# A change to a kernel

A Trainium2 kernel in raw Bass for eight cores. Each change is traced through the code before it is run; then its result is given, and at the end why.

## The inputs

From the reference program:

~~~python
D_MODEL = 1024
BATCH = 8
SEQ = 4096
DEPTH = 2
D_MIX = D_MODEL
D_A = D_MIX // 2
D_B = D_MIX - D_A
GROUP_DIM = 64
K_A = 3
K_B = 31
N_MEM = 256
N_XHEADS = 4
XHEAD_DIM = D_MODEL // N_XHEADS
D_FF = 4 * D_MODEL
D_IN = 3 * D_A + 2 * D_B
EPS = 1e-6
kernel_name = "hybrid_shortconv_conformer_memxattn"
def setup_inputs(seed: int = 0) -> dict:
    key = jax.random.key(seed)
    ks = jax.random.split(key, 20)
    f32 = jnp.float32
    def nrm(k, shape, scale):
        return jax.random.normal(k, shape, f32) * scale
    def gain(k, shape):
        return 1.0 + 0.02 * jax.random.normal(k, shape, f32)
    res_scale = (2.0 * DEPTH) ** -0.5
    return {
        "x": nrm(ks[0], (BATCH, SEQ, D_MODEL), 1.0),
        "mem": nrm(ks[1], (BATCH, N_MEM, D_MODEL), 1.0),
        "norm_mix_g": gain(ks[2], (DEPTH, D_MODEL)),
        "w_in": nrm(ks[3], (DEPTH, D_MODEL, D_IN), D_MODEL ** -0.5),
        "conv_a_w": nrm(ks[4], (DEPTH, K_A, D_A), K_A ** -0.5),
        "conv_b_w": nrm(ks[5], (DEPTH, K_B, D_B), K_B ** -0.5),
        "conv_b_bias": nrm(ks[6], (DEPTH, D_B), 0.02),
        "ln_b_g": gain(ks[7], (DEPTH, D_B)),
        "ln_b_b": nrm(ks[8], (DEPTH, D_B), 0.02),
        "w_out": nrm(ks[9], (DEPTH, D_MIX, D_MODEL), D_MIX ** -0.5 * res_scale),
        "norm_x_g": gain(ks[10], (DEPTH, D_MODEL)),
        "norm_mem_g": gain(ks[11], (DEPTH, D_MODEL)),
        "w_q": nrm(ks[12], (DEPTH, D_MODEL, D_MODEL), D_MODEL ** -0.5),
        "w_kv": nrm(ks[13], (DEPTH, D_MODEL, 2 * D_MODEL), D_MODEL ** -0.5),
        "w_xo": nrm(ks[14], (DEPTH, D_MODEL, D_MODEL), D_MODEL ** -0.5 * res_scale),
        "norm_ffn_g": gain(ks[15], (DEPTH, D_MODEL)),
        "w_up": nrm(ks[16], (DEPTH, D_MODEL, D_FF), D_MODEL ** -0.5),
        "w_down": nrm(ks[17], (DEPTH, D_FF, D_MODEL), D_FF ** -0.5 * res_scale),
        "final_g": gain(ks[18], (D_MODEL,)),
    }
~~~

## The kernel

This version passes the check below. Parts that the changes do not touch are left out, as marked.

~~~python
from contextlib import ExitStack
import numpy as np
import concourse.bass as bass
import concourse.mybir as mybir
from concourse.bass_utils import run_bass_kernel_spmd
F32 = mybir.dt.float32
BF16 = mybir.dt.bfloat16
ALU = mybir.AluOpType
AF = mybir.ActivationFunctionType
AX = mybir.AxisListType
D = 1024
SEQ = 4096
NB = 8
NMEM = 256
DEPTH = 2
T = 512
NS = 2
TT = NS * T
# ... lines 19 to 21 left out
PH = 4
TAU = T // PH
CW = NS * TAU
CH = 128 // PH
NG = 4 * PH
NM = (KB - 1 + PH - 1) // PH + 1
HM = NM - 1
GC = 2
RING = 10
SLOT = GC * NM * 128
C_G, C_V, C_C, C_H, C_B = 0, 2, 4, 6, 8
# ... lines 33 to 42 left out
W_VW = 12
NWB_L = 16
V_MIX, V_X, V_FFN, V_MEM, V_CA = 0, 8, 16, 24, 32
V_CBB = 44
V_LNG = V_CBB + NG
V_LNB = V_LNG + NG
NV_L = V_LNB + NG
V_FINAL = DEPTH * NV_L
V_EPS = V_FINAL + 8
V_EPSQ = V_FINAL + 9
NV = V_FINAL + 10
class Buf:
# ... lines 55 to 58 left out
        self.full = w if dt == F32 else w.bitcast(BF16)
    def c(self, j, a=0, b=None):
        b = self.stride if b is None else b
        return self.full[:, j * self.stride + a:j * self.stride + b]
    def r3(self, j0, j1, a=0, b=None):
        b = self.stride if b is None else b
        w = self.full[:, j0 * self.stride:j1 * self.stride]
        return w.rearrange("p (c t) -> p c t", t=self.stride)[:, :, a:b]
# ... lines 67 to 69 left out
    def hit(self, *key):
        self.n += self.step
        assert self.at.setdefault(key, self.n) == self.n, key
        return self.sem
# ... lines 74 to 84 left out
    def wait_ge(self, sig, *key):
        if not self.live:
            return
        v = sig.at[key]
        if self.seen.get(sig.sem.name, 0) < v:
            self.seen[sig.sem.name] = v
            self.e.wait_ge(sig.sem, v)
def load_order(ntiles, nlayers):
    def kv(l, hd):
        return [("f", l * NW_L + C_K + hd), ("f", l * NW_L + C_VP + hd)]
    def prod(l, hd):
        return [("f", l * NW_L + C_QT + hd), ("f", l * NW_L + C_XO + hd), ("s", (l, "A", hd)), ("s", (l, "W", hd))]
    seq = []
# ... lines 98 to 111 stand in the diff
        for cc in range(8):
            seq += [("f", w + C_UP + 2 * cc), ("f", w + C_UP + 2 * cc + 1)]
            if n == 0 and nlayers > 1:
                seq += prod(1, cc // 2) if cc % 2 else kv(1, cc // 2)
        seq += [("f", w + C_DN + i) for i in range(16)]
    return seq
# ... lines 118 to 130 left out
def build_nc(ntiles=SEQ // TT, nlayers=DEPTH):
# ... lines 132 to 134 left out
    wts = nc.dram_tensor("wts", [DEPTH * NW_L, 128, 2048], F32, kind="ExternalInput").ap()
    vecs = nc.dram_tensor("vecs", [128, NV], F32, kind="ExternalInput").ap()
    bands = nc.dram_tensor("bands", [DEPTH * 8, 128, SLOT], F32, kind="ExternalInput").ap()
    cst = nc.dram_tensor("cst", [128, 256], F32, kind="ExternalInput").ap()
    outT = nc.dram_tensor("outT", [D, SEQ], F32, kind="ExternalOutput").ap()
    wbf = nc.dram_tensor("wbf", [DEPTH * 8, 128, SLOT], BF16, kind="Internal").ap()
    waq = nc.dram_tensor("waq", [DEPTH * 2, 128, 4096], BF16, kind="Internal").ap()
    wvw = nc.dram_tensor("wvw", [DEPTH, 128, 8192], BF16, kind="Internal").ap()
# ... lines 143 to 146 left out
    seq = load_order(ntiles, nlayers)
    ATT = attend_order()
    with ExitStack() as es:
        ARENA_BYTES = 212800
        arena = es.enter_context(nc.sbuf_tensor("arena", [128, ARENA_BYTES // 4], F32))[:, :]
        psums = [es.enter_context(nc.psum_tensor(f"ps{i}", [128, 512], F32))[:, :] for i in range(8)]
# ... lines 153 to 166 left out
        bones = alloc(128, BF16, 128)
        identb = alloc(128, BF16, 128)
        gluh = [alloc(NG * HM, BF16, HM) for _ in range(DEPTH)]
# ... lines 170 to 174 left out
        tmps = [alloc(T, F32) for _ in range(6)]
# ... lines 176 to 180 left out
        RB = [alloc(T, F32) for _ in range(NS)]
# ... lines 182 to 186 left out
        glc = alloc(NG * (HM + CW), BF16, HM + CW)
        cb = alloc(NG * CW, F32, CW)
        chb = [alloc(PH * (TAU + 1), F32, TAU + 1) for _ in range(3)]
        cva = [alloc(T, F32, TAU) for _ in range(8)]
# ... lines 191 to 194 left out
        ln_sb, ln_qb = alloc(2 * CW, BF16, CW), alloc(2 * CW, BF16, CW)
        ln_m, ln_v = alloc(CW, F32, CW), alloc(CW, F32, CW)
        assert off[0] <= glc.off
        yb = Buf(arena, glc.off, NG * CW, BF16, CW)
# ... lines 199 to 210 left out
        full = signal("full")
        xg0, mn, ini = signal("xg0"), signal("mn"), signal("ini")
        gr, glud, cr, chv, cvt = (signal(x) for x in ("gr", "glud", "cr", "chv", "cvt"))
        gh, lad, lnm, lnc, ya = (signal(x) for x in ("gh", "lad", "lnm", "lnc", "ya"))
        res, ac, mx, nb, ri, pnd = (signal(x) for x in ("res", "ac", "mx", "nb", "ri", "pnd"))
        trd, hidd, dsc, fin, fed = (signal(x) for x in ("trd", "hidd", "dsc", "fin", "fed"))
        gate, tap, cbv, cbq, lnr, ybd = (signal(x) for x in ("gate", "tap", "cbv", "cbq", "lnr", "ybd"))
        xgd, sqd, rr, px, tra, rel, fea = (signal(x) for x in ("xgd", "sqd", "rr", "px", "tra", "rel", "fea"))
        gra, hin, hout, cvr, pnp = (signal(x) for x in ("gra", "hin", "hout", "cvr", "pnp"))
# ... lines 220 to 229 left out
        bank_of, freed = Table(), Table()
        gate_tile, chb_of, soft_tmp, relu_tmp, sq_of = Table(), Table(), Table(), Table(), Table()
# ... lines 232 to 238 left out
        def vcol(c):
            return vec.full[:, c:c + 1]
        def phased(b, k, s):
            return b.full[:, k * TT:(k + 1) * TT].rearrange("p (q s t) -> p q s t", q=PH, s=NS)[:, :, s, :]
        def p4(ap):
            return ap.rearrange("p (q t) -> p q t", q=PH)
# ... lines 245 to 249 left out
        for p, key in enumerate(seq):
# ... lines 251 to 263 left out
        def pe_program(q):
            e = q.e
            rot, ring, last = [0], [0], {}
            def bank(key, b=None):
                if b is None:
                    b = rot[0] % 7
                    rot[0] += 1
                if b in last:
                    q.wait_ge(released[last[b][0]], *last[b])
                last[b] = key
                bank_of[key] = b
                return psums[b]
# ... lines 276 to 288 left out
            def group(key, p, jj, rhs, ready):
# ... lines 290 to 292 left out
                for k in range(8):
                    ready(k)
                    ins = e.matmul(ps, lhsT=w3[:, k, jj * 128:(jj + 1) * 128], rhs=rhs(k), start=(k == 0), stop=(k == 7))
                ins.then_inc(full.hit(*key), 1)
            def in_group(kind, n, p, jj, s, j, stage="O"):
                group((kind, n, s, j), p, jj, lambda k: part(xg, k, s), lambda k: wait_xg(n, stage, s, k))
            def chan(n, stage, s, src):
# ... lines 300 to 302 left out
                e.matmul(ps, lhsT=ones.full, rhs=src.full, start=True, stop=True).then_inc(full.hit(*key), 1)
# ... lines 304 to 308 left out
            def gates(n, jp):
                l = n % nlayers
                sg, sv = take("f", l * NW_L + C_G + jp), take("f", l * NW_L + C_V + jp)
                for s in range(NS):
                    for jj in range(2):
                        in_group("G", n, sg, jj, s, 2 * jp + jj)
                        if jp == 0 and jj == 0:
                            if n == 0:
                                chan_next(n, s)
                            elif l > 0 and s == 1:
                                chan(n, "mix", 1, accb[1])
                            elif l == 0 and s == 1:
                                chan(n - 1, "fin", 1, accb[1])
                    for jj in range(2):
                        in_group("V", n, sv, jj, s, 2 * jp + jj)
                free((sg, sv), ("V", n, 1, 2 * jp + 1))
            def taps(n, jp):
                l = n % nlayers
                sc, sh = take("f", l * NW_L + C_C + jp), take("f", l * NW_L + C_H + jp)
                for s in range(NS):
# ... lines 329 to 334 stand in the diff
                for cc in range(8):
                    p = take("c" if n < nlayers else "b", (l * 8 if n < nlayers else l * NWB_L + W_CONV) + cc)
                    key = ("cv", n, cc)
                    ps = bank(key)
                    q.wait_ge(loaded(p), p)
                    for gg in range(GC):
# ... lines 341 to 343 left out
                        q.wait_ge(gh, n, 0)
                        g0 = g * glc.stride
                        for m in range(NM):
                            ins = e.matmul(ps[:, gg * CW:(gg + 1) * CW],
                                           lhsT=slots[p % RING].full[:, (gg * NM + m) * 128:(gg * NM + m + 1) * 128],
# ... lines 349 to 369 stand in the diff
                for w, which in ((C_K, 0), (C_VP, 1)):
                    p = take("f", l * NW_L + w + hd)
                    key = ("K", l, hd, which)
                    ps = bank(key)
                    q.wait_ge(loaded(p), p)
                    w3 = wk(p, 256)
                    for eb in range(2):
                        for k in range(8):
                            q.wait_ge(mn, l, k)
                            ins = e.matmul(ps[:, eb * 256:eb * 256 + 256], lhsT=w3[:, k, eb * 128:(eb + 1) * 128],
                                           rhs=memn[l].c(k), start=(k == 0), stop=(k == 7))
                    ins.then_inc(full.hit(*key), 1)
                    free((p,), key)
            def prod(l, hd):
# ... lines 384 to 386 left out
                for dp in range(4):
# ... lines 388 to 391 left out
                    for dd in range(2):
                        db = dp * 2 + dd
                        for eb in range(2):
                            ins = e.matmul(ps[:, dd * 256:dd * 256 + 256], lhsT=w3[:, eb, db * 128:(db + 1) * 128],
                                           rhs=b.c(eb), start=(eb == 0), stop=(eb == 1))
                    ins.then_inc(full.hit(*key), 1)
# ... lines 398 to 400 left out
                for mc in range(2):
                    for dh in range(2):
# ... lines 403 to 406 left out
                        for eb in range(2):
                            ins = e.matmul(ps, lhsT=b.full[:, 512 + eb * 256 + mc * 128:512 + eb * 256 + (mc + 1) * 128],
# ... lines 409 to 419 left out
            def attend(n):
# ... lines 421 to 433 left out
                def score(s, i):
# ... lines 435 to 438 left out
                    for k in range(8):
# ... lines 440 to 442 left out
                        ins = e.matmul(ps, lhsT=xg.full[:, k * TT + t0:k * TT + t0 + 128], rhs=wk(p, 512)[:, k % 4, :],
# ... lines 444 to 453 left out
                def turn(s, i):
# ... lines 455 to 457 left out
                    P = pn[soft_tile(s, i)]
# ... lines 459 to 469 left out
                for kh in range(2):
                    for m in range(6):
# ... lines 472 to 474 left out
                        for k in range(4 * kh, 4 * kh + 4):
                            y_ready(0, k)
                            ins = e.matmul(pss[m], lhsT=w3[:, k, (m % 2) * 128:(m % 2 + 1) * 128], rhs=phased(ycat, k, 0),
# ... lines 478 to 512 left out
            def down(n):
                l = n % nlayers
                last_layer = l == nlayers - 1
                for m in range(8):
                    w = [take("f", l * NW_L + C_DN + 2 * m + i) for i in range(2)]
                    for s in range(NS):
# ... lines 519 to 522 left out
                        for k in range(32):
# ... lines 524 to 531 left out
                            ins = e.matmul(ps, lhsT=wk(p, 128)[:, k % 16, :], rhs=part(hid, k, s), start=(k == 0), stop=(k == 31))
                        ins.then_inc(full.hit(*key), 1)
                    free(w, ("D", n, 1, m))
            def mem_norm():
                key = ("M",)
                ps = bank(key, 7)
                for c in range(8):
                    q.wait_ge(sqd, "M", c)
                    ins = e.matmul(ps[:, 0:NMEM], lhsT=ones.full, rhs=sqs[c // 2].full[:, (c % 2) * NMEM:(c % 2 + 1) * NMEM],
                                   start=(c == 0), stop=(c == 7))
                ins.then_inc(full.hit(*key), 1)
# ... lines 543 to 556 stand in the diff
                down(n)
            chan(NP - 1, "fin", 1, accb[1])
        def act_program(q):
            e = q.e
            tnext, snext = [0], [0]
            tlast, slast = {}, {}
            touched = [0]
            def touch(func):
                c = 1 + touched[0] % 15
                touched[0] += 1
                e.activation(out=dummy.full[:, c:c + 1], in_=dummy.full[:, 0:1], func=func)
            def tmp(sigs, key):
                b = tnext[0] % 6
                tnext[0] += 1
                if b in tlast:
                    for sig, k in tlast[b]:
                        q.wait_ge(sig, *k)
                tlast[b] = [(sig, key) for sig in sigs]
                return b
            def square(n, stage, s, m, src, first):
                if m == 0:
                    e.activation(out=first.full, in_=src, func=AF.Square).then_inc(sqd.hit(n, stage, s, m), 1)
# ... lines 579 to 584 left out
                e.activation(out=sqs[b].full, in_=src, func=AF.Square).then_inc(sqd.hit(n, stage, s, m), 1)
                sq_of[(n, stage, s, m)] = b
            def chan(key, r1, r2):
# ... lines 588 to 590 left out
                e.activation(out=base.full, in_=ps, func=AF.Ln, scale=1.0 / D, bias=vcol(V_EPS)).then_inc(rr.hit("ln", *key), 1)
# ... lines 592 to 596 left out
                if r1 is not None:
# ... lines 598 to 600 left out
                    e.activation(out=r1.full, in_=base.full, func=AF.Exp, scale=-0.5).then_inc(rr.hit(*key), 1)
            def use_next(n, c, s):
                src = xst[c % 2].c(s)
                q.wait_ge(xs[c % 2], n + 1, c)
                square(n, "N", s, c, src, RA[s])
                q.wait_ge(full, "U", n, 1, 31)
                e.activation(out=part(xg, c, s), in_=src, func=AF.Copy, scale=vcol(V_MIX + c)).then_inc(xgd.hit(n + 1, "O", s, c), 1)
            def gates(n, jp):
                l = n % nlayers
                for s in range(NS):
                    if jp == 0:
                        if n == 0 or (l > 0 and s == 1):
                            chan(("R", n, "mix", s), RA[s], RB[s])
                        elif l == 0 and s == 1:
                            chan(("R", n - 1, "fin", s), RC[s], None)
                    for jj in range(2):
                        key = ("G", n, s, 2 * jp + jj)
# ... lines 618 to 638 stand in the diff
                    ps = psums[bank_of[key]]
                    for gg in range(GC):
                        g = GC * cc + gg
                        i_ = e.activation(out=cb.c(g), in_=ps[:, gg * CW:(gg + 1) * CW], func=AF.Identity, bias=vcol(vb + V_CBB + g))
                    i_.then_inc(cbv.hit(*key), 1)
                    q.wait_ge(cbv, *key)
                    sq = ln_q
                    if cc:
                        convsq[(n, cc)] = tmp((lad,), (n, cc, 1))
                        sq = tmps[convsq[(n, cc)]]
                    e.activation(out=sq.full, in_=cb.full[:, GC * cc * CW:GC * (cc + 1) * CW], func=AF.Square).then_inc(cbq.hit(n, cc), 1)
            def norm(n):
                q.wait_ge(lnm, n, 3)
                e.activation(out=ln_v.full, in_=ln_v.full, func=AF.Ln, scale=1.0, bias=vcol(V_EPS)).then_inc(lnr.hit(n, 0), 1)
# ... lines 653 to 666 stand in the diff
                        prod(l, hd - 1)
                prod(l, 3)
            def prod(l, hd):
                slot_free(q, place_of[("s", (l, "A", hd))][0])
                for dp in (0, 2):
                    key = ("Qa", l, hd, dp)
                    q.wait_ge(full, *key)
                    o, i_ = fold_q(l, hd, dp)
                    e.activation(out=o, in_=i_, func=AF.Copy).then_inc(fea.hit(*key), 1)
                slot_free(q, place_of[("s", (l, "W", hd))][0])
                for mc in range(2):
                    key = ("Va", l, hd, mc)
                    q.wait_ge(full, *key)
                    o, i_ = fold_v(l, hd, mc, 0)
                    e.activation(out=o, in_=i_, func=AF.Copy).then_inc(fea.hit(*key), 1)
            def resid(n, stage, s, m, gcol, nxt):
                q.wait_ge(res, stage, n, s, m)
                hm = h[s].c(m)
                if gcol is not None:
                    e.activation(out=part(xg, m, s), in_=hm, func=AF.Copy, scale=vcol(gcol + m)).then_inc(xgd.hit(*nxt, s, m), 1)
                square(n, stage, s, m, hm, acc[s])
            def attend(n):
                l = n % nlayers
                vb = l * NV_L
                for m in range(8):
                    resid(n, "O", 0, m, vb + V_X, (n, "S"))
                for kind, s, i in ATT:
                    if kind == "O":
                        resid(n, "O", s, i, vb + V_X, (n, "S"))
                    elif kind == "S":
                        if i == 0:
                            key = ("R", n, "tok", s)
                            q.wait_ge(full, *key)
                            e.activation(out=rtok[s].full, in_=psums[7][:, 0:4], func=AF.Ln, scale=256.0 / D,
                                         bias=vcol(V_EPSQ)).then_inc(rr.hit("ln", *key), 1)
# ... lines 702 to 710 left out
                        for hh in range(2):
                            i_ = e.activation(out=t.full[:, hh * NMEM:(hh + 1) * NMEM], in_=ps[:, hh * NMEM:(hh + 1) * NMEM], func=AF.Exp,
                                              scale=rtok[s].c(i % 4), bias=b.c(2 + hh), accum_out=b.c(4 + hh))
# ... lines 714 to 753 left out
            q.wait_ge(ini, "dummy")
            for i in (1, 3):
                e.dma_start(out=h[0].r3(2 * i, 2 * i + 2), in_=xT3[:, 2 * i:2 * i + 2, 0:T]).then_inc(xa[i].hit(0), 16)
# ... lines 757 to 760 left out
            for n in range(NP):
                if n == 0:
                    chan(("R", 0, "mix", 0), RA[0], RB[0])
                    for jj in range(2):
                        key = ("G", n, 0, jj)
                        q.wait_ge(gr, *key)
                        t = tmps[gate_tile[key]].full
# ... lines 768 to 771 left out
                    chan(("R", 0, "mix", 1), RA[1], RB[1])
                    for jj in range(2):
                        key = ("G", n, 1, jj)
                        q.wait_ge(gr, *key)
                        t = tmps[gate_tile[key]].full
                        e.activation(out=t, in_=t, func=AF.Sigmoid).then_inc(gate.hit(*key), 1)
                    for c in range(8):
                        q.wait_ge(mld[c // 4], 0)
                        if c % 2 == 0:
# ... lines 781 to 803 stand in the diff
                down(n)
            chan(("R", NP - 1, "fin", 1), RC[1], None)
        def fold_q(l, hd, dp):
            ps = psums[bank_of[("Qd" if dp % 2 else "Qa", l, hd, dp)]]
            return slots[place_of[("s", (l, "A", hd))][0] % RING].full[:, dp * 512:(dp + 1) * 512], ps
        def fold_v(l, hd, mc, dh):
            ps = psums[bank_of[("Vd" if dh else "Va", l, hd, mc)]]
            o = slots[place_of[("s", (l, "W", hd))][0] % RING].full[:, dh * 1024:(dh + 1) * 1024]
            return o.rearrange("p (i r) -> p i r", r=512)[:, :, mc * 256:(mc + 1) * 256], ps.rearrange("p (i c) -> p i c", c=256)
        def dve_program(q):
# ... lines 814 to 816 left out
            chnext = [0]
            chlast = {}
            def tmp(sig, key):
                b = tnext[0] % 6
                tnext[0] += 1
                if b in tlast:
                    q.wait_ge(tlast[b][0], *tlast[b][1])
                tlast[b] = (sig, key)
                return b
# ... lines 826 to 839 left out
            def gate_in(n, s, j):
# ... lines 841 to 845 left out
                e.tensor_tensor(out=tmps[b].full, in0=psums[bank_of[key]], in1=RA[s].full, op=ALU.mult).then_inc(gr.hit(*key), 1)
            def gate_out(n, s, j):
# ... lines 848 to 850 left out
                e.tensor_tensor(out=phased(glu, j, s), in0=p4(psums[bank_of[key]]), in1=p4(tmps[gate_tile[("G", n, s, j)]].full),
                                op=ALU.mult).then_inc(glud.hit(*key), 1)
            def final(n, s, c):
                q.wait_ge(rr, "R", n, "fin", s)
                e.scalar_tensor_tensor(out=h[s].c(c), in0=h[s].c(c), scalar=vcol(V_FINAL + c), in1=RC[s].full, op0=ALU.mult,
                                       op1=ALU.mult).then_inc(fin.hit(n, s, c), 1)
            def gates(n, jp):
                for s in range(NS):
                    for jj in range(2):
                        gate_in(n, s, 2 * jp + jj)
                    for jj in range(2):
                        gate_out(n, s, 2 * jp + jj)
                        if jp == 0 and n and n % nlayers == 0:
                            for c in range(4 * jj, 4 * jj + 4):
                                final(n - 1, s, c)
                    if jp == 0 and s == 0 and n and n % nlayers:
                        add_square(n - 1, "D", 1, 7)
            def taps2(n, s, j):
                l = n % nlayers
                cv, c = cva[s * 4 + j], chb[chb_of[(n, s, j)]]
                q.wait_ge(tap, n, s, j)
                q.wait_ge(chv, "H", n, s, j)
                q.wait_ge(hin, n, s, j)
                for i, (k, lag) in enumerate(((1, 1), (0, 2))):
                    w = vcol(l * NV_L + V_CA + 4 * k + j)
                    if i:
                        q.wait_ge(cvt, n, s, j, 0)
                        q.wait_ge(cvt, n, s, j, 1)
                    hi, lo = cv.r3(lag, PH), cv.r3(0, lag)
                    e.scalar_tensor_tensor(out=hi, in0=c.r3(0, PH - lag, 1, TAU + 1), scalar=w, in1=hi, op0=ALU.mult,
# ... lines 881 to 910 stand in the diff
                q.wait_ge(cbv, "cv", n, cc)
                pair = cb.full[:, GC * cc * CW:GC * (cc + 1) * CW]
                if cc > 1:
                    q.wait_ge(lad, n, cc - 1, 0)
                e.tensor_tensor(out=(ln_sb if cc == 7 else ln_s).full, in0=cb.full[:, 0:2 * CW] if cc == 1 else ln_s.full, in1=pair,
                                op=ALU.add).then_inc(lad.hit(n, cc, 0), 1)
                q.wait_ge(cbq, n, cc)
                if cc > 1:
                    q.wait_ge(lad, n, cc - 1, 1)
                e.tensor_tensor(out=(ln_qb if cc == 7 else ln_q).full, in0=ln_q.full, in1=tmps[convsq[(n, cc)]].full,
                                op=ALU.add).then_inc(lad.hit(n, cc, 1), 1)
            def conv(n):
                for i in range(PH):
# ... lines 924 to 927 left out
                e.tensor_copy(out=gluh[n % nlayers].r3(0, NG), in_=glc.r3(0, NG, CW, CW + HM)).then_inc(gh.hit(n, 1), 1)
            def norm_stats(n):
# ... lines 930 to 932 left out
                e.tensor_scalar(out=ln_m.full, in0=ps[:, 0:CW], scalar1=1.0 / 512, scalar2=None, op0=ALU.mult).then_inc(lnm.hit(n, 0), 1)
                q.wait_ge(lnm, n, 0)
                e.tensor_tensor(out=ln_v.full, in0=ln_m.full, in1=ln_m.full, op=ALU.mult).then_inc(lnm.hit(n, 1), 1)
# ... lines 936 to 940 left out
            def norm_row(b, s):
                return b.full[:, s * TAU:(s + 1) * TAU].unsqueeze(1).to_broadcast([128, NG // 4, TAU])
            def centre(n, s, a):
                blk = cb.r3(NG // 4 * a, NG // 4 * (a + 1), s * TAU, (s + 1) * TAU)
                e.tensor_tensor(out=blk, in0=blk, in1=norm_row(ln_m, s), op=ALU.subtract).then_inc(lnc.hit(n, s, a, 0), 1)
            def scale(n, s, a):
                blk = cb.r3(NG // 4 * a, NG // 4 * (a + 1), s * TAU, (s + 1) * TAU)
                q.wait_ge(lnr, n, 1)
                q.wait_ge(lnc, n, s, a, 0)
                e.tensor_tensor(out=blk, in0=blk, in1=norm_row(ln_v, s), op=ALU.mult).then_inc(lnc.hit(n, s, a, 1), 1)
            def gate_b(n):
                def b_out(s, j):
                    key = ("B", n, s, j)
                    q.wait_ge(full, *key)
# ... lines 955 to 984 stand in the diff
                    key = ("K", l, hd, which)
                    q.wait_ge(full, *key)
                    if l:
                        q.wait_ge(ac, 0, "X", 1, 7)
                    e.tensor_copy(out=kvt[hd % 2].full[:, which * 512:which * 512 + 512], in_=psums[bank_of[key]]).then_inc(fed.hit(*key), 1)
            def prod(l, hd):
                slot_free(q, place_of[("s", (l, "A", hd))][0])
                for dp in (1, 3):
                    key = ("Qd", l, hd, dp)
                    q.wait_ge(full, *key)
                    o, i_ = fold_q(l, hd, dp)
                    e.tensor_copy(out=o, in_=i_).then_inc(fed.hit(*key), 1)
                slot_free(q, place_of[("s", (l, "W", hd))][0])
                for mc in range(2):
                    key = ("Vd", l, hd, mc)
                    q.wait_ge(full, *key)
                    o, i_ = fold_v(l, hd, mc, 1)
                    e.tensor_copy(out=o, in_=i_).then_inc(fed.hit(*key), 1)
# ... lines 1003 to 1008 left out
            def resid(n, stage, s, m):
# ... lines 1010 to 1014 left out
                e.tensor_tensor(out=hm, in0=hm, in1=psums[bank_of[key]], op=ALU.add).then_inc(res.hit(*key), 1)
# ... lines 1016 to 1064 left out
            def down(n):
# ... lines 1066 to 1068 left out
                prev = None
                for d in range(16):
# ... lines 1071 to 1076 left out
                    prev = (m, s)
# ... lines 1078 to 1082 left out
                    e.tensor_tensor(out=t, in0=psums[bank_of[key]], in1=RC[s].full, op=ALU.mult).then_inc(dsc.hit(*key), 1)
# ... lines 1084 to 1087 left out
            e.memset(ones.full, 1.0).then_inc(ini.hit("ones"), 1)
            e.memset(dummy.full, 1.0).then_inc(ini.hit("dummy"), 1)
            for l in range(DEPTH):
                e.memset(gluh[l].full, 0.0).then_inc(ini.hit("gluh", l), 1)
                e.memset(chh[l].full, 0.0).then_inc(ini.hit("chh", l), 1)
# ... lines 1093 to 1095 left out
            for n in range(NP):
                if n == 0:
# ... lines 1098 to 1101 left out
                    for c in range(8):
                        xg_first(1, c)
                        add_square(-1, "N", 1, c)
                    gate_in(0, 1, 0)
# ... lines 1106 to 1112 stand in the diff
                    q.wait_ge(rr, "M")
                    for l in range(nlayers):
                        for c in range(8):
                            e.scalar_tensor_tensor(out=memn[l].c(c), in0=memf[c // 4].c(c % 4), scalar=vcol(l * NV_L + V_MEM + c),
# ... lines 1117 to 1126 stand in the diff
                gate_b(n)
                attend(n)
                up(n)
                down(n)
            for s in range(NS):
# ... lines 1132 to 1140 left out
        def fill(q, at, upto, mine):
            while at[0] < min(upto, len(seq)):
# ... lines 1143 to 1153 left out
                if kind == "b":
                    l, i = cid // NWB_L, cid % NWB_L
                    if i < W_AQ:
                        m, src = SLOT, wbf[l * 8 + i]
                        q.wait_ge(stored("c", l * 8 + i), "c", l * 8 + i)
                    elif i < W_VW:
                        hp, kh = (i - W_AQ) // 2, (i - W_AQ) % 2
                        m, src = 2048, waq[l * 2 + hp][:, kh * 2048:(kh + 1) * 2048]
                        for hd in range(2 * hp, 2 * hp + 2):
                            q.wait_ge(stored("s", (l, "A", hd)), "s", (l, "A", hd))
                    else:
                        m, src = 2048, wvw[l][:, (i - W_VW) * 2048:(i - W_VW + 1) * 2048]
# ... lines 1166 to 1168 left out
                else:
                    m, src = (SLOT, bands[cid]) if kind == "c" else (2048, wts[cid])
                    q.e.dma_start(out=slot.full[:, 0:m], in_=src).then_inc(ldp[p % RING].hit(p), 16)
        def store(q, kind, cid):
# ... lines 1173 to 1176 left out
            if kind == "c":
                out, src = wbf[cid], slot
            elif cid[1] == "A":
                l, hd = cid[0], cid[2]
                out = waq[l * 2 + hd // 2].rearrange("p (k c) -> p k c", c=512)[:, :, (hd % 2) * 256:(hd % 2 + 1) * 256]
                src = slot[:, 0:2048].rearrange("p (k c) -> p k c", c=256)
            else:
                l, hd = cid[0], cid[2]
                out = wvw[l].rearrange("p (i r) -> p i r", r=2048)[:, :, hd * 512:(hd + 1) * 512]
                src = slot[:, 0:2048].rearrange("p (i r) -> p i r", r=512)
            q.e.dma_start(out=out, in_=src).then_inc(st[i % 4].hit(kind, cid), 16)
        def layout_in(q, n, half):
            for a in range(PH):
# ... lines 1190 to 1192 left out
                for z in range(PH // 2):
                    qq = PH // 2 * half + z
                    i_ = glu.full[a * CH:(a + 1) * CH, :].rearrange("p (j q t) -> p j q t", j=4, q=PH)[:, :, qq, :]
                    o = glc.full[qq * CH:(qq + 1) * CH, 4 * a * glc.stride:(4 * a + 4) * glc.stride]
                    o = o.rearrange("p (g t) -> p g t", t=glc.stride)[:, :, HM:HM + CW]
                    ins = q.e.dma_start(out=o, in_=i_)
# ... lines 1199 to 1214 left out
        def pool_program(q):
            e = q.e
            at = [0]
            def upto(n, c, kind="f"):
                fill(q, at, place(n, c, kind) + 1 + RING, "f")
            def gates(n, jp):
                for s in range(NS):
                    for jj in range(2):
                        key = ("G", n, s, 2 * jp + jj)
                        q.wait_ge(gate, *key)
                        t = tmps[gate_tile[key]].full
                        e.tensor_tensor(out=t, in0=t, in1=RA[s].full, op=ALU.mult).then_inc(gra.hit(*key), 1)
                upto(n, C_V + jp)
            def taps2(n, s, j):
                q.wait_ge(cvt, n, s, j, 3)
                e.tensor_tensor(out=cva[s * 4 + j].full, in0=cva[s * 4 + j].full, in1=RA[s].full, op=ALU.mult).then_inc(cvr.hit(n, s, j), 1)
            def taps(n, jp):
                l = n % nlayers
                prev = None
                for s in range(NS):
                    for jj in range(2):
                        j = 2 * jp + jj
                        c = chb[chb_of[(n, s, j)]]
                        hh = chh[l].full[:, 2 * j:2 * j + 2].unsqueeze(2)
                        q.wait_ge(cr, "C", n, s, j)
                        if s:
                            q.wait_ge(hout, n, 0, j)
                        elif n >= nlayers:
                            q.wait_ge(hout, n - nlayers, 1, j)
                        else:
                            q.wait_ge(ini, "chh", l)
                        e.tensor_copy(out=c.r3(PH - 2, PH, 0, 1), in_=hh).then_inc(hin.hit(n, s, j), 1)
                        q.wait_ge(chv, "H", n, s, j)
                        q.wait_ge(hin, n, s, j)
                        e.tensor_copy(out=hh, in_=c.r3(PH - 2, PH, TAU, TAU + 1)).then_inc(hout.hit(n, s, j), 1)
                        if prev is not None:
                            taps2(*prev)
                        prev = (n, s, j)
                taps2(*prev)
                upto(n, C_H + jp)
            def attend(n):
                def late(kind, s, i):
                    if kind == "S":
# ... lines 1258 to 1260 left out
                        e.tensor_scalar(out=P.c(tb, NMEM, 2 * NMEM), in0=tmps[soft_tmp[("S", n, s, i)]].full[:, NMEM:2 * NMEM],
                                        scalar1=b.full[:, 7:8], scalar2=None, op0=ALU.mult).then_inc(pnp.hit(n, s, i), 1)
                behind = [None, None]
                for kind, s, i in ATT:
# ... lines 1265 to 1270 left out
                    elif kind == "S" and s == 1 and i % 4 == 3:
                        upto(n, W_AQ + 2 * (i // 4) + 1, "b")
                late(*behind[0])
                late(*behind[1])
                upto(n, W_VW + 3, "b")
# ... lines 1276 to 1283 left out
                    kv(l, hd)
                    if hd > 0:
                        prod(l, hd - 1)
                prod(l, 3)
# ... lines 1288 to 1301 stand in the diff
                    layout_out(q, n, s, 1)
                attend(n)
                for cc in range(8):
                    upto(n, C_UP + 2 * cc + 1)
# ... lines 1306 to 1310 left out
                for m in range(8):
                    upto(n, C_DN + 2 * m + 1)
        def sp_program(q):
            e = q.e
            at = [0]
            def upto(n, c, kind="f"):
                fill(q, at, place(n, c, kind) + 1 + RING, "b")
# ... lines 1318 to 1323 left out
            def put(n, s):
                t0 = n // nlayers * TT + s * T
                for i in range(4):
                    q.wait_ge(fin, n, s, 2 * i + 1)
                    e.dma_start(out=outT3[:, 2 * i:2 * i + 2, t0:t0 + T], in_=h[s].r3(2 * i, 2 * i + 2)).then_inc(od[s * 4 + i].hit(n), 16)
            def get(n, s, i):
                t0 = n // nlayers * TT + s * T
                q.wait_ge(od[s * 4 + i], n - 1)
                e.dma_start(out=h[s].r3(2 * i, 2 * i + 2), in_=xT3[:, 2 * i:2 * i + 2, t0:t0 + T]).then_inc(xa[s * 4 + i].hit(n // nlayers), 16)
# ... lines 1333 to 1340 left out
            for s in range(NS):
                for i in range(4):
# ... lines 1343 to 1346 left out
                    e.dma_start(out=h[s].r3(2 * i, 2 * i + 2), in_=xT3[:, 2 * i:2 * i + 2, s * T:(s + 1) * T]).then_inc(xa[s * 4 + i].hit(0), 16)
            e.dma_start(out=cstf.full, in_=cst).then_inc(cld.hit(0), 16)
            for i in range(2):
                e.dma_start(out=memf[i].r3(0, 4), in_=memT3[:, 4 * i:4 * i + 4, :]).then_inc(mld[i].hit(0), 16)
            for n in range(NP):
                l, ti = n % nlayers, n // nlayers
                if l == 0 and n:
                    put(n - 1, 0)
# ... lines 1355 to 1364 stand in the diff
                for cc in range(8):
                    if ti == 0:
                        p = place(n, cc, "b")
                        q.wait_ge(ldp[p % RING], p)
                        store(q, "c", l * 8 + cc)
                    else:
                        upto(n, W_CONV + cc, "b")
# ... lines 1372 to 1377 stand in the diff
                upto(n, C_OUT + 3)
                for i in range(2):
                    upto(n, W_AQ + 2 * i + 1, "b")
                upto(n, W_VW + 3, "b")
                for cc in range(8):
                    upto(n, C_UP + 2 * cc + 1)
# ... lines 1384 to 1388 left out
                for m in range(8):
                    upto(n, C_DN + 2 * m + 1)
            n = NP - 1
            for s in range(NS):
# ... lines 1393 to 1493 left out
~~~

## The check

Each version is built for the chip and then run in the instruction-level simulator with its race detector on. The run must end, and the outputs must be finite and agree with the reference within bounds. A version can fail by a data race, a semaphore race, a deadlock, NaN or inf, wrong values, a read of memory that it has not written, or a refusal by the build. The simulator fills memory that was never written with NaN and refuses most reads of bytes that still belong to an earlier tile. The race detector takes semaphore waits and drains, with what follows from them, as order. Queue order serves between TensorE's matmuls and transposes, except in the row-tile case below; on another engine it does not order a compute instruction's write after an earlier compute instruction's read, whatever the distance. It also counts as data races, when nothing orders them, two engines on one PSUM bank and 32-partition quadrant, reads included; two matmuls from different row tiles of one tiling mode into one bank and quadrant; and two Pool instructions in which different Q7 cores both read or both write the same 16 partitions, the cores being counted from each operand's start partition. A wait on an engine's compute instruction covers its earlier compute instructions. Most reads of SBUF or PSUM bytes last written under another tensor's name are refused, padding included.

## Change 1, to the kernel above

~~~diff
--- before.py
+++ after.py
@@ -98,14 +98,14 @@
     for n in range(ntiles * nlayers):
         l = n % nlayers
         w, b = l * NW_L, l * NWB_L
-        for jp in range(2):
-            seq += [("f", w + c + jp) for c in (C_G, C_V, C_C, C_H)]
+        seq += [("f", w + c + jp) for jp in range(2) for c in (C_G, C_V)]
+        seq += [("f", w + C_C), ("f", w + C_H)]
         seq += [("c", l * 8 + i) if n < nlayers else ("b", b + W_CONV + i) for i in range(8)]
         if n == 0:
             for hd in range(4):
                 seq += kv(0, hd) + (prod(0, hd - 1) if hd else [])
             seq += prod(0, 3)
-        seq += [("f", w + C_B), ("f", w + C_B + 1)]
+        seq += [("f", w + c) for c in (C_C + 1, C_H + 1, C_B, C_B + 1)]
         seq += [("f", w + C_OUT + i) for i in range(4)]
         seq += [("b", b + W_AQ + i) for i in range(4)]
         seq += [("b", b + W_VW + i) for i in range(4)]
@@ -329,6 +329,8 @@
                     for jj in range(2):
                         in_group("C", n, sc, jj, s, 2 * jp + jj)
                         in_group("H", n, sh, jj, s, 2 * jp + jj)
+                        if jp and s == 0 and jj == 0:
+                            norm_sums(n)
                 free((sc, sh), ("H", n, 1, 2 * jp + 1))
             def conv(n):
                 l = n % nlayers
@@ -349,21 +351,21 @@
                                            rhs=glc.full[:, g0 + HM - m:g0 + HM - m + CW], start=(m == 0), stop=(m == NM - 1))
                     ins.then_inc(full.hit(*key), 1)
                     free((p,), key)
+            def norm_sums(n):
+                key = ("LN", n)
+                ps = bank(key, 7)
+                q.wait_ge(ini, "bones")
+                q.wait_ge(lad, n, 7, 0)
+                q.wait_ge(lad, n, 7, 1)
+                for i, src in enumerate((ln_sb, ln_qb)):
+                    for u in range(2):
+                        ins = e.matmul(ps[:, i * CW:(i + 1) * CW], lhsT=bones.full, rhs=src.c(u), start=(u == 0), stop=(u == 1))
+                ins.then_inc(full.hit(*key), 1)
             def gate_b(n):
                 l = n % nlayers
                 ps_ = [take("f", l * NW_L + C_B), take("f", l * NW_L + C_B + 1)]
                 for b in range(8):
                     s, j = b // 4, b % 4
-                    if b == 2:
-                        key = ("LN", n)
-                        ps = bank(key, 7)
-                        q.wait_ge(ini, "bones")
-                        q.wait_ge(lad, n, 7, 0)
-                        q.wait_ge(lad, n, 7, 1)
-                        for i, src in enumerate((ln_sb, ln_qb)):
-                            for u in range(2):
-                                ins = e.matmul(ps[:, i * CW:(i + 1) * CW], lhsT=bones.full, rhs=src.c(u), start=(u == 0), stop=(u == 1))
-                        ins.then_inc(full.hit(*key), 1)
                     in_group("B", n, ps_[j // 2], j % 2, s, j)
                 free(ps_, ("B", n, 1, 3))
             def kv(l, hd):
@@ -543,14 +545,14 @@
             q.wait_ge(ini, "ones")
             for n in range(NP):
                 gates(n, 0)
+                gates(n, 1)
                 taps(n, 0)
                 if n == 0:
                     mem_norm()
-                gates(n, 1)
-                taps(n, 1)
                 conv(n)
                 if n == 0:
                     fold(0)
+                taps(n, 1)
                 gate_b(n)
                 attend(n)
                 up(n)
@@ -618,21 +620,21 @@
                         q.wait_ge(gr, *key)
                         t = tmps[gate_tile[key]].full
                         e.activation(out=t, in_=t, func=AF.Sigmoid).then_inc(gate.hit(*key), 1)
-            def taps(n, jp):
-                l = n % nlayers
+            def last_tap(n, s, j):
+                q.wait_ge(chv, "H", n, s, j)
+                cv, c = cva[s * 4 + j], chb[chb_of[(n, s, j)]]
+                e.activation(out=cv.r3(0, PH), in_=c.r3(0, PH, 1, TAU + 1), func=AF.Copy,
+                             scale=vcol(n % nlayers * NV_L + V_CA + 2 * 4 + j)).then_inc(tap.hit(n, s, j), 1)
+            def taps(n):
                 for s in range(NS):
-                    for jj in range(2):
-                        j = 2 * jp + jj
-                        q.wait_ge(chv, "H", n, s, j)
-                        cv, c = cva[s * 4 + j], chb[chb_of[(n, s, j)]]
-                        e.activation(out=cv.r3(0, PH), in_=c.r3(0, PH, 1, TAU + 1), func=AF.Copy,
-                                     scale=vcol(l * NV_L + V_CA + 2 * 4 + j)).then_inc(tap.hit(n, s, j), 1)
+                    for j in range(2):
+                        last_tap(n, s, j)
             def conv(n):
                 vb = n % nlayers * NV_L
                 for i in range(PH):
                     for z in range(2):
                         q.wait_ge(si[i][z], n)
-                q.wait_ge(chv, "H", n, 1, 3)
+                q.wait_ge(chv, "H", n, 1, 1)
                 for cc in range(8):
                     key = ("cv", n, cc)
                     q.wait_ge(full, *key)
@@ -653,14 +655,25 @@
                 q.wait_ge(lnr, n, 0)
                 e.activation(out=ln_v.full, in_=ln_v.full, func=AF.Exp, scale=-0.5).then_inc(lnr.hit(n, 1), 1)
                 touch(AF.Silu)
-            def swish(n, s):
+            def swish(n, s, a):
                 vb = n % nlayers * NV_L
+                q.wait_ge(lnc, n, s, a, 1)
+                for g in range(NG // 4 * a, NG // 4 * (a + 1)):
+                    i_ = e.activation(out=yb.c(g, s * TAU, (s + 1) * TAU), in_=cb.c(g, s * TAU, (s + 1) * TAU), func=AF.Silu,
+                                      scale=vcol(vb + V_LNG + g), bias=vcol(vb + V_LNB + g))
+                i_.then_inc(ybd.hit(n, s, a), 1)
+            def swish_and_taps(n):
+                last_tap(n, 0, 2)
+                norm(n)
+                last_tap(n, 0, 3)
+                swish(n, 0, 0)
+                swish(n, 0, 1)
+                last_tap(n, 1, 2)
+                swish(n, 0, 2)
+                swish(n, 0, 3)
+                last_tap(n, 1, 3)
                 for a in range(4):
-                    q.wait_ge(lnc, n, s, a, 1)
-                    for g in range(NG // 4 * a, NG // 4 * (a + 1)):
-                        i_ = e.activation(out=yb.c(g, s * TAU, (s + 1) * TAU), in_=cb.c(g, s * TAU, (s + 1) * TAU), func=AF.Silu,
-                                          scale=vcol(vb + V_LNG + g), bias=vcol(vb + V_LNB + g))
-                    i_.then_inc(ybd.hit(n, s, a), 1)
+                    swish(n, 1, a)
             def fold(l):
                 for hd in range(4):
                     if hd > 0:
@@ -781,23 +794,20 @@
                             q.wait_ge(ac, -1, "N", 1, 7)
                         e.activation(out=sqs[c // 2].full[:, (c % 2) * NMEM:(c % 2 + 1) * NMEM], in_=memf[c // 4].c(c % 4),
                                      func=AF.Square).then_inc(sqd.hit("M", c), 1)
-                    taps(n, 0)
+                else:
+                    gates(n, 0)
+                gates(n, 1)
+                touch(AF.Ln)
+                taps(n)
+                if n == 0:
                     q.wait_ge(full, "M")
                     e.activation(out=rmem.full, in_=psums[7][:, 0:NMEM], func=AF.Ln, scale=1.0 / D, bias=vcol(V_EPS)).then_inc(rr.hit("ln", "M"), 1)
                     q.wait_ge(rr, "ln", "M")
                     e.activation(out=rmem.full, in_=rmem.full, func=AF.Exp, scale=-0.5).then_inc(rr.hit("M"), 1)
-                else:
-                    gates(n, 0)
-                    taps(n, 0)
-                gates(n, 1)
-                touch(AF.Ln)
-                taps(n, 1)
                 conv(n)
                 if n == 0:
                     fold(0)
-                norm(n)
-                swish(n, 0)
-                swish(n, 1)
+                swish_and_taps(n)
                 touch(AF.Ln)
                 attend(n)
                 up(n)
@@ -881,30 +891,31 @@
                                            op1=ALU.add).then_inc(cvt.hit(n, s, j, 2 * i), 1)
                     e.scalar_tensor_tensor(out=lo, in0=c.r3(PH - lag, PH, 0, TAU), scalar=w, in1=lo, op0=ALU.mult,
                                            op1=ALU.add).then_inc(cvt.hit(n, s, j, 2 * i + 1), 1)
-            def taps(n, jp):
-                prev = None
-                for s in range(NS):
-                    for jj in range(2):
-                        j = 2 * jp + jj
-                        key = ("C", n, s, j)
-                        b = tmp(chv, ("H", n, s, j))
-                        q.wait_ge(full, *key)
-                        e.tensor_tensor(out=tmps[b].full, in0=psums[bank_of[key]], in1=RB[s].full, op=ALU.mult).then_inc(cr.hit(*key), 1)
-                        key = ("H", n, s, j)
-                        cbuf = chb_of[(n, s, j)] = chnext[0] % 3
-                        chnext[0] += 1
-                        if cbuf in chlast:
-                            q.wait_ge(cvt, *chlast[cbuf], 3)
-                            q.wait_ge(hout, *chlast[cbuf])
-                        chlast[cbuf] = (n, s, j)
-                        q.wait_ge(full, *key)
-                        q.wait_ge(cr, "C", n, s, j)
-                        e.tensor_tensor(out=chb[cbuf].r3(0, PH, 1, TAU + 1), in0=p4(psums[bank_of[key]]), in1=p4(tmps[b].full),
-                                        op=ALU.mult).then_inc(chv.hit(*key), 1)
-                        if prev is not None:
-                            taps2(*prev)
-                        prev = (n, s, j)
-                taps2(*prev)
+            def taps1(n, s, j):
+                key = ("C", n, s, j)
+                b = tmp(chv, ("H", n, s, j))
+                q.wait_ge(full, *key)
+                e.tensor_tensor(out=tmps[b].full, in0=psums[bank_of[key]], in1=RB[s].full, op=ALU.mult).then_inc(cr.hit(*key), 1)
+                key = ("H", n, s, j)
+                cbuf = chb_of[(n, s, j)] = chnext[0] % 3
+                chnext[0] += 1
+                if cbuf in chlast:
+                    q.wait_ge(cvt, *chlast[cbuf], 3)
+                    q.wait_ge(hout, *chlast[cbuf])
+                chlast[cbuf] = (n, s, j)
+                q.wait_ge(full, *key)
+                q.wait_ge(cr, "C", n, s, j)
+                e.tensor_tensor(out=chb[cbuf].r3(0, PH, 1, TAU + 1), in0=p4(psums[bank_of[key]]), in1=p4(tmps[b].full),
+                                op=ALU.mult).then_inc(chv.hit(*key), 1)
+            def taps(n):
+                taps1(n, 0, 0)
+                taps1(n, 0, 1)
+                taps2(n, 0, 0)
+                taps1(n, 1, 0)
+                taps2(n, 0, 1)
+                taps1(n, 1, 1)
+                taps2(n, 1, 0)
+                taps2(n, 1, 1)
             def conv_adds(n, cc):
                 if cc == 0:
                     return
@@ -955,30 +966,38 @@
                     q.wait_ge(cvr, n, s, j)
                     e.tensor_tensor(out=phased(ycat, j, s), in0=p4(psums[bank_of[key]]), in1=p4(cva[s * 4 + j].full),
                                     op=ALU.mult).then_inc(ya.hit(*key), 1)
-                b_out(0, 0)
-                b_out(0, 1)
+                taps1(n, 0, 2)
                 norm_stats(n)
                 centre(n, 0, 0)
+                taps1(n, 0, 3)
+                taps2(n, 0, 2)
+                scale(n, 0, 0)
                 centre(n, 0, 1)
+                taps1(n, 1, 2)
+                taps2(n, 0, 3)
+                scale(n, 0, 1)
+                centre(n, 0, 2)
+                taps1(n, 1, 3)
+                taps2(n, 1, 2)
+                scale(n, 0, 2)
+                centre(n, 0, 3)
+                b_out(0, 0)
+                taps2(n, 1, 3)
+                b_out(0, 1)
+                scale(n, 0, 3)
                 b_out(0, 2)
-                centre(n, 0, 2)
-                scale(n, 0, 0)
+                centre(n, 1, 0)
                 b_out(0, 3)
-                centre(n, 0, 3)
-                scale(n, 0, 1)
+                scale(n, 1, 0)
+                centre(n, 1, 1)
                 b_out(1, 0)
-                scale(n, 0, 2)
+                scale(n, 1, 1)
                 b_out(1, 1)
-                scale(n, 0, 3)
+                centre(n, 1, 2)
+                scale(n, 1, 2)
                 b_out(1, 2)
-                centre(n, 1, 0)
-                centre(n, 1, 1)
+                centre(n, 1, 3)
                 b_out(1, 3)
-                centre(n, 1, 2)
-                scale(n, 1, 0)
-                centre(n, 1, 3)
-                scale(n, 1, 1)
-                scale(n, 1, 2)
                 scale(n, 1, 3)
             def kv(l, hd):
                 for which in range(2):
@@ -1106,7 +1125,9 @@
                     gate_in(0, 1, 1)
                     gate_out(0, 1, 0)
                     gate_out(0, 1, 1)
-                    taps(0, 0)
+                    gates(0, 1)
+                    e.tensor_copy(out=glc.r3(0, NG, 0, HM), in_=gluh[0].r3(0, NG)).then_inc(gh.hit(0, 0), 1)
+                    taps(0)
                     q.wait_ge(cld, 0)
                     e.tensor_copy(out=identb.full, in_=cstf.c(0)).then_inc(ini.hit("ident"), 1)
                     e.tensor_copy(out=bones.full, in_=cstf.c(1)).then_inc(ini.hit("bones"), 1)
@@ -1117,10 +1138,9 @@
                                                    in1=rmem.full, op0=ALU.mult, op1=ALU.mult).then_inc(mn.hit(l, c), 1)
                 else:
                     gates(n, 0)
-                    taps(n, 0)
-                gates(n, 1)
-                e.tensor_copy(out=glc.r3(0, NG, 0, HM), in_=gluh[n % nlayers].r3(0, NG)).then_inc(gh.hit(n, 0), 1)
-                taps(n, 1)
+                    gates(n, 1)
+                    e.tensor_copy(out=glc.r3(0, NG, 0, HM), in_=gluh[n % nlayers].r3(0, NG)).then_inc(gh.hit(n, 0), 1)
+                    taps(n)
                 conv(n)
                 if n == 0:
                     fold(0)
@@ -1288,14 +1308,14 @@
             fill(q, at, RING, "f")
             for n in range(NP):
                 gates(n, 0)
-                taps(n, 0)
                 gates(n, 1)
                 layout_in(q, n, 1)
-                taps(n, 1)
+                taps(n, 0)
                 for cc in range(8):
                     upto(n, W_CONV + cc, "b")
                 if n == 0:
                     fold(0)
+                taps(n, 1)
                 for s in range(NS):
                     if s == 1:
                         upto(n, C_B + 1)
@@ -1355,10 +1375,9 @@
                 upto(n, C_V)
                 if l == 0 and n:
                     put(n - 1, 1)
-                upto(n, C_H)
                 upto(n, C_V + 1)
                 layout_in(q, n, 0)
-                upto(n, C_H + 1)
+                upto(n, C_H)
                 if l == 0 and n:
                     for i in range(8):
                         get(n, i // 4, i % 4)
@@ -1372,6 +1391,7 @@
                 if n == 0:
                     for hd in range(4):
                         keep(0, hd)
+                upto(n, C_H + 1)
                 layout_out(q, n, 0, 0)
                 upto(n, C_B + 1)
                 layout_out(q, n, 1, 0)
~~~

### Trace

1. The diff, hunk by hunk.
 - `load_order`: weights become G0 V0 G1 V1 C0 H0, bands, fold, C1 H1 B0 B1. Touches ring order.
 - PE `taps`: calls `norm_sums(n)` after C/H of (s=0, j=2). Bank 7.
 - PE `gate_b`: the LN block moves into `norm_sums`; same operands.
 - PE main: gates 0, gates 1, taps 0, mem_norm, conv, fold, taps 1, gate_b.
 - ACT: `last_tap` split out; `taps` covers j=0,1; `conv` waits on `chv` (n,1,1) instead of (n,1,3).
 - ACT: `swish` per quarter; new `swish_and_taps`. Signals `tap`, `lnc`, `ybd`.
 - ACT main: reordered to match.
 - DVE: `taps1` split out, `taps` covers j=0,1; `gate_b` interleaves taps1, taps2, centre, scale and b_out for j=2,3.
 - DVE main: halo copy into `glc` before `taps`.
 - Pool and SP: taps(n,1) and the H1 prefetch move after conv and fold.

2. Ring order. Does PE take weights in `seq` order? PE takes G0,V0,G1,V1 in two `gates`, then C0,H0, bands 0..7, fold(0) entries at n=0, C1,H1, then B0,B1. The new `seq` reads the same. SP calls `upto(n, C_H)` after `C_V + 1` and `upto(n, C_H + 1)` after the bands and `keep`; Pool's calls follow the same order. This closes by the line `for c in (C_C + 1, C_H + 1, C_B, C_B + 1)`.

3. PE banks and LN. `norm_sums` waits `lad` (n,7,0) and (n,7,1). DVE issues those in its `conv`, ahead of `gate_b`, and by then PE has issued the whole convolution. DVE's `taps1(n, 0, 2)` needs full C and H of (0,2), issued by PE just before `norm_sums`. No cycle here. Rotating banks: C02 H02 C03 H03 C12 H12 C13 take seven, and H13 takes the bank of C02, released after `taps1(0,2)`. DVE reaches `b_out(0,0)` only after `taps1(1,3)`, so B groups wait on releases that DVE makes earlier. Order consistent. At n=0, bank 7 is used by the mix sums, M, then LN, on every engine in that order.

4. Halo copy. At n=0 `gluh[0]` is read after the DVE memset; DVE has in between waited on results that depend on its own later `gr` increments (gate_in, sigmoid, Pool multiply, gate_out), and a wait on an engine's compute instruction covers its earlier compute instructions. Closed by ACT's `q.wait_ge(gr, *key)` and the `gate`/`gra` chain after it.

5. The tiles `tmps`. ACT and DVE count through the same six tiles with separate counters (`tnext[0] % 6` in each). ACT `conv` writes tiles from cc=1 on; DVE must have finished its earlier tap tiles. The last DVE tap tile before conv is now that of (1,1), and the wait is `q.wait_ge(chv, "H", n, 1, 1)`: closed. The reverse: DVE `taps1(n,0,2)` writes a tile after DVE's own read in `conv_adds(7)`. `conv_adds(7)` waits `lad` (n,6,1), so only the cc=7 tile is in question. At n=0 the fold lies between: C02's bank was last held by a `Qd` product seven allocations earlier, released by DVE's `fed`, which DVE issues after `conv`. At n>0 C02's bank was last the conv bank of cc=1, released through ACT, and nothing printed makes DVE wait for `lad` (n,7,1) before that write. Whether the two counters meet on one tile depends on uses in omitted lines, so this stays a possible race for later trips.

6. `chb`, three buffers. Per n the indices are 0..7 in the order (0,0),(0,1),(1,0),(1,1),(0,2),(0,3),(1,2),(1,3). `taps1(1,1)` reuses (0,0)'s buffer, whose taps2 is done; `taps1(1,3)` (index 7) reuses (0,2)'s, whose `taps2` precedes it in `gate_b`. Pool's `hin` write waits only on `cr`, but Pool has by then run `taps2` of two indices earlier, which waits `cvt` and covers the buffer's former reader. Closed by Pool's `q.wait_ge(cvt, n, s, j, 3)`.

7. ACT against DVE in the late part, at n=0. Question: does every wait in one order refer to something the other has already issued?
 ACT order in `swish_and_taps`: T02, norm, T03, swish(0,0), swish(0,1), T12, swish(0,2), swish(0,3), T13, then swish(1,0..3).
 DVE order: taps1 02, stats, centre 00, taps1 03, taps2 02, scale 00, centre 01, taps1 12, taps2 03, scale 01, centre 02, taps1 13, taps2 12, scale 02, centre 03, b_out 00, taps2 13, b_out 01, scale 03.
 First trips: taps2 02 waits `tap` (0,0,2): T02 is ACT's first, needing only `chv` of taps1 02. Scale 00 waits `lnr` (0,1) from ACT's norm, which waits `lnm` from stats. Taps2 03 waits T03, after norm. Good.
 Middle: swish 00 and 01 need scale 00 and 01, both before taps2 12 on DVE. T12 follows, and taps2 12 proceeds. Scale 02 lets swish 02 run.

8. Last trip of that interleaving. ACT next issues `swish(n, 0, 3)`, beginning `q.wait_ge(lnc, n, s, a, 1)` with (0,0,3,1). That increment belongs to `scale(n, 0, 3)`. On DVE, `scale(n, 0, 3)` stands after `taps2(n, 1, 3)` and `b_out(0, 1)`. `taps2(n, 1, 3)` opens with `q.wait_ge(tap, n, s, j)`, key (0,1,3), incremented only by `last_tap(n, 1, 3)`. On ACT that line stands after `swish(n, 0, 3)`.
 So ACT waits at swish 03 for scale 03; DVE waits at taps2 13 for T13, queued behind that swish.

9. Could a count let either wait through? `hit` adds one step per increment in program order and `wait_ge` asks for exactly the key's value. When DVE stops at taps2 13, `lnc` has been raised by centre 00..03 and scale 00..02, seven times; scale 03 is the eighth. `tap` has been raised seven times at n=0 (four in `taps`, then T02, T03, T12), and T13 is the eighth. Neither value can arrive from elsewhere. The `seen` shortcut cannot skip them, since neither engine has waited on a later key. The Trainium skill's PSUM page calls the ScalarE and VectorE queues strict FIFO, so neither can pass its blocked instruction.

10. Remaining places. Pool stops at its last `taps2`, waiting for `cvt` (0,1,3,3); PE fills its banks and stops behind `ya`. They follow from the same cycle and break nothing by themselves.

11. Ranking. The cycle of step 8 is certain on every schedule, at the first trip n=0. The possible tile race of step 5 concerns n>0, beyond the stop. The forecast is a deadlock between ACT at `swish(n, 0, 3)` and DVE at `taps2(n, 1, 3)`.

Verdict before the run: it deadlocks (chance of passing: 2 in 100).

### Result

The version deadlocked.

~~~text
DeadlockException: Deadlock detected!
simulate(): machine quiescent with 5 timeline(s) still parked — deadlock:
  Core 0: ACT waits for DVE, DVE waits for ACT.
  Core 0: ACT is stuck at I-19707 (EventSemaphore, just before kernel.py:662): lnc (Sem112) is 7 and must be >= 8. DVE I-25249 (TensorTensor, kernel.py:961) would add 1, but comes 13 instructions after I-25236, where DVE is stuck; 120 more instructions would add to it.
  Core 0: DVE is stuck at I-25236 (EventSemaphore, just before kernel.py:890): tap (Sem126) is 7 and must be >= 8. ACT I-19713 (Activation, kernel.py:626) would add 1, but comes 6 instructions after I-19707, where ACT is stuck; 56 more instructions would add to it.
  Core 0: SP is stuck at I-33715 (EventSemaphore, just before kernel.py:1230): ybd (Sem130) is 3 and must be >= 4. ACT I-19711 (Activation, kernel.py:662) would add 1, but comes 4 instructions after I-19707, where ACT is stuck; 60 more instructions would add to it.
  Core 0: PE is stuck at I-913 (EventSemaphore, just after kernel.py:295): ya (Sem113) is 1 and must be >= 2. DVE I-25247 (TensorTensor, kernel.py:967) would add 1, but comes 11 instructions after I-25236, where DVE is stuck; 62 more instructions would add to it.
  Core 0: PL is stuck at I-31939 (EventSemaphore, just before kernel.py:1250): cvt (Sem108) is 28 and must be >= 32. DVE I-25239 (TensorScalarPtr, kernel.py:890) would add 1, but comes 3 instructions after I-25236, where DVE is stuck; 227 more instructions would add to it.
~~~

## Trying a fix

Step 8 found this cycle: ACT waits for lnc 8 from scale(n, 0, 3), DVE for tap 8 from last_tap(n, 1, 3), which must move ahead of that swish. Step 5's possible tile race before taps1(n, 0, 2) is also closed by waiting for lad (n, 7, 1).

~~~diff
--- before.py
+++ after.py
@@ -671,6 +671,6 @@
                 last_tap(n, 1, 2)
                 swish(n, 0, 2)
+                last_tap(n, 1, 3)
                 swish(n, 0, 3)
-                last_tap(n, 1, 3)
                 for a in range(4):
                     swish(n, 1, a)
@@ -967,4 +967,5 @@
                     e.tensor_tensor(out=phased(ycat, j, s), in0=p4(psums[bank_of[key]]), in1=p4(cva[s * 4 + j].full),
                                     op=ALU.mult).then_inc(ya.hit(*key), 1)
+                q.wait_ge(lad, n, 7, 1)
                 taps1(n, 0, 2)
                 norm_stats(n)
~~~

The moved tap needs only chv of taps1(n, 1, 3), which DVE issues before scale(n, 0, 2), and DVE waits for that tap only at taps2(n, 1, 3), which stands after scale(n, 0, 2), so swish(n, 0, 2) ahead of it cannot close a cycle. DVE then passes taps2(n, 1, 3) and reaches scale 03. The added lad wait names an increment DVE issued in conv, so it cannot block. The remaining risk is a race in late phases or trips that the deadlock hid, perhaps over left-out buffers. Chance of passing: 80 in 100.

The patched version passed the check.

The pass confirms that moving `last_tap(n, 1, 3)` ahead of `swish(n, 0, 3)` cures the deadlock, in the simulator and not on a chip. The interleaving stays; only `swish(n, 0, 3)` now queues behind one more tap. The `lad` wait is not proven: no run tested it alone, and the race it guards against, only called possible, rests on left-out tile uses. The printed lines show no other such cycle. The try's word "must" is too strong: putting `scale(n, 0, 3)` ahead of `taps2(n, 1, 3)` on DVE would break this cycle too (not run).

## Why change 1 failed

The deciding rule, that a queue cannot pass its blocked instruction, comes from the Trainium skill's PSUM page, which calls the ScalarE and VectorE queues strict FIFO. Before the change ACT issued every tap before `norm` and the swishes, and DVE every `taps2` before `gate_b`, so no tap stood behind a swish. The skill's page on hangs lists unsatisfiable waits as a cause, so a chip would hang too (not run).

The trace in hindsight. The forecast was right. Step 8 decided it, and the counts of step 9 hold. One clause of step 6 is loose: Pool's `hin` write does not wait only on `cr`, since the code also waits on `hout` or `ini`; those waits guard `chh`, not the `chb` buffer. Step 10 named Pool and PE correctly and left out SP, which waits on `ybd`.

Steps 3, 4 and 5 rest in part on left-out lines: which bank `chan` takes, the waits inside `gate_out`, how banks are released, and the full tile counts.

The failing run settles the stop at n=0 only. Step 5's possible tile race at n>0 was never reached there, so that run neither shows nor excludes it. The patched version's pass does not exclude it either, since that version adds `q.wait_ge(lad, n, 7, 1)` before `taps1(n, 0, 2)`, the very wait that step 5 found missing.

To carry over. When work is interleaved into in-order engine programs that signal each other, write out their orders in full and check that no wait's producer stands, directly or through other engines, behind a wait on something the waiting engine issues later.
